# A change to a kernel

A Trainium2 kernel in Tile for eight cores. Each change is traced through the code before it is run; then its result is given, and at the end why.

## The inputs

From the reference program:

~~~python
D_MODEL = 1024
BATCH = 1
SEQ = 1024
DEPTH = 1
D_MIX = D_MODEL
SC_WIDTH = D_MIX // 4
SC_GROUPS = 4
SC_KERNEL = 3
GDN_WIDTH = D_MIX // 2
GDN_HEADS = 4
GDN_HEAD_DIM = GDN_WIDTH // GDN_HEADS
GDN_CONV = 4
GDN_CHUNK = 64
SB_WIDTH = D_MIX - SC_WIDTH - GDN_WIDTH
SB_HEADS = 4
SB_HEAD_DIM = SB_WIDTH // SB_HEADS
SB_BLOCK = 128
D_FF = 256 * ((8 * D_MODEL // 3 + 255) // 256)
FFN_CONV = 3
NORM_EPS = 1e-6
SPLIT_SIZES = (SC_WIDTH, SC_WIDTH, SC_WIDTH,
               GDN_WIDTH, GDN_WIDTH, GDN_WIDTH, GDN_WIDTH, GDN_HEADS, GDN_HEADS,
               SB_WIDTH, SB_WIDTH, SB_WIDTH)
D_IN_PROJ = 3 * SC_WIDTH + 4 * GDN_WIDTH + 2 * GDN_HEADS + 3 * SB_WIDTH
kernel_name = 'hymba_style_conv_gdn_stickbreaking_hybrid'
_drawn_inputs = setup_float32
def setup_float32(seed: int = 0) -> dict:
    key = jax.random.key(0)
    ks = jax.random.split(key, 16)
    f32 = jnp.float32
    nrm = lambda k, shape: jax.random.normal(k, shape, f32)
    dt = jnp.exp(jax.random.uniform(ks[6], (DEPTH, GDN_HEADS), f32, np.log(1e-3), np.log(1e-1)))
    return {
        'x': nrm(ks[0], (BATCH, SEQ, D_MODEL)),
        'w_norm_mix': 1.0 + 0.02 * nrm(ks[1], (DEPTH, D_MODEL)),
        'w_mix_in': nrm(ks[2], (DEPTH, D_MODEL, D_IN_PROJ)) * D_MODEL ** -0.5,
        'w_sconv': nrm(ks[3], (DEPTH, SC_KERNEL, SC_WIDTH)) * SC_KERNEL ** -0.5,
        'w_gdn_conv': nrm(ks[4], (DEPTH, GDN_CONV, 3 * GDN_WIDTH)) * GDN_CONV ** -0.5,
        'gdn_a_log': jnp.log(jax.random.uniform(ks[5], (DEPTH, GDN_HEADS), f32, 1.0, 16.0)),
        'gdn_dt_bias': dt + jnp.log(-jnp.expm1(-dt)),
        'w_gdn_norm': 1.0 + 0.02 * nrm(ks[7], (DEPTH, GDN_HEAD_DIM)),
        'w_mix_out': nrm(ks[8], (DEPTH, D_MIX, D_MODEL)) * D_MIX ** -0.5,
        'w_norm_ffn': 1.0 + 0.02 * nrm(ks[9], (DEPTH, D_MODEL)),
        'w_ffn_up': nrm(ks[10], (DEPTH, D_MODEL, 2 * D_FF)) * D_MODEL ** -0.5,
        'w_ffn_conv': nrm(ks[11], (DEPTH, FFN_CONV, 2 * D_FF)) * FFN_CONV ** -0.5,
        'w_ffn_down': nrm(ks[12], (DEPTH, D_FF, D_MODEL)) * D_FF ** -0.5,
        'w_norm_final': 1.0 + 0.02 * nrm(ks[13], (D_MODEL,)),
    }
def setup_float32(seed=0):
    import zlib
    import numpy as np
    out = dict(_drawn_inputs(seed))
    spreads = {}
    factors = {'w_gdn_norm': 7.349, 'w_norm_ffn': 4.347, 'w_norm_final': 2.742}
    for name, (base, spread) in spreads.items():
        noise = np.random.default_rng([zlib.crc32(name.encode()), seed]).standard_normal(out[name].shape)
        drawn = base * np.exp(spread * noise) if base else spread * noise
        out[name] = __import__('jax').numpy.asarray(drawn.astype(out[name].dtype))
    for name, factor in factors.items():
        out[name] = (out[name] * factor).astype(out[name].dtype)
    return out
def setup_inputs():
    return {k: jnp.asarray(v).astype(jnp.bfloat16) for k, v in setup_float32(0).items()}
~~~

## The kernel

This version passes the check below. Parts that the changes do not touch are left out, as marked.

~~~python
import contextlib
import numpy as np
import ml_dtypes
import concourse.bass as bass
from concourse import mybir
from concourse.libnrt import (
    PhysicalAddress,
    get_dma_mask_from_physical,
    logical_to_physical_core_id,
)
BF = mybir.dt.bfloat16
F32 = mybir.dt.float32
ACTF = mybir.ActivationFunctionType
ALU = mybir.AluOpType
PSUM = bass.MemoryType.PSUM
POOL = mybir.EngineType.Pool
RG = [list(range(8))]
EPS = 1e-6
NEG = -1e30
def input_shard_spec():
    return {"w_ffn_down": (None, None, "hbm")}
def _phys(arm, rank):
    lg = arm.logical - arm.logical % 8 + rank
    return logical_to_physical_core_id(lg, arm.node_id_4, trn_type="TRN2")
def _route(arm, src, dst):
    ps, pd = _phys(arm, src), _phys(arm, dst)
    return PhysicalAddress.from_phys(pd), get_dma_mask_from_physical(ps, pd)
def _exchange(tc, stream, shared, plan, acquire):
    dests = [[d for d, _, _ in plan(r)] for r in range(8)]
    with tc.collective(
        replica_groups=RG, shared_outs=shared, sems=1, stream=stream
    ) as cc:
        (sem,) = cc.sems
        for arm in tc.SwitchCoreId([POOL], n=256):
            me = arm.logical % 8
            if not dests[me]:
                cc.wait_entry_barrier(synchronizes=shared)
            for dst, out_ap, in_ap in plan(me):
                pa, mask = _route(arm, me, dst)
                cc.remote_dma(
                    out_ap,
                    in_ap,
                    remote_sem=sem,
                    pid=pa.pnc,
                    routing_id=pa.rid,
                    dma_engine_mask=mask,
                )
            inc = sum(
                _route(arm, r, me)[1].bit_count()
                for r in range(8)
                for d in dests[r]
                if d == me
            )
            if inc:
                cc.wait_inc(sem, inc, acquire=acquire)
I32 = mybir.dt.int32
SYNC = mybir.DependencyClass.Sync
ORD = {mybir.EngineType.PE, mybir.EngineType.Activation, mybir.EngineType.DVE}
NOSYNC = mybir.DependencyClass.NoSync
def _tables():
    P = 128
    i = np.arange(P)
    ident = np.eye(P)
    ones = np.ones((P, P))
    tri = np.where(i[:, None] >= i[None, :], -1.0, 0.0)
    strict = np.where(i[:, None] > i[None, :], 1.0, 0.0)
    upinc = np.where(i[None, :] >= i[:, None], 1.0, 0.0)
    def blk(n):
        return np.where(i[:, None] // n == i[None, :] // n, 1.0, 0.0)
    b8 = strict * blk(8)
    lv = [strict * (blk(2 * n) - blk(n)) for n in (8, 16, 32, 64)]
    later = np.where(i[None, :] <= i[:, None], NEG, 0.0)
    bf = np.concatenate(
        [ident, -ident, later, -ones, tri, strict, upinc, -b8] + [-m for m in lv], axis=1
    )
    f32 = np.concatenate([ones, upinc], axis=1)
    core = np.zeros((8, P, 16))
    for c in range(8):
        p = c // 2
        core[c, :, 0:3] = np.where(np.arange(3) < p, 0.0, NEG)[None, :]
        core[c, :, 8] = 0.0 if p == 0 else 1.0
    return (
        bf.astype(ml_dtypes.bfloat16),
        f32.astype(np.float32),
        core.astype(np.float32),
    )
def kernel(tc, ins, outs):
    nc = tc.nc
    V, A, G, T, S = nc.vector, nc.scalar, nc.gpsimd, nc.tensor, nc.sync
    bf_np, f32_np, core_np = _tables()
# ... lines 91 to 105 left out
    pid_t = T.partition_id()
    t512 = T.snap((pid_t % 2) * 512)
    t128 = [T.snap(((pid_t + 1) % 2) * 128), T.snap((pid_t % 2) * 128)]
    x_d = ins["x"][0]
    win = ins["w_mix_in"][0].rearrange("(k p) c -> p k c", p=128)
    def dep(later, earlier, cls):
        tc.add_manual_dep(
            later.ins, earlier.ins.name, mybir.DependencyInfo(cls, mybir.DependencyReason.DATA), reason="order"
        )
    with contextlib.ExitStack() as st:
        cp = st.enter_context(tc.tile_pool(name="cp", bufs=1))
        wk2 = st.enter_context(tc.tile_pool(name="wk2", bufs=2))
        cur_pool = [cp]
        def sb(shape, dt, name, pool=None):
            return (pool or cur_pool[0]).tile(shape, dt, name=name)
        chm = tc.tile_pool(name="ch", bufs=1)
        ch = chm.__enter__()
        cur_pool[0] = ch
        e1m = tc.tile_pool(name="e1", bufs=1)
        e1 = e1m.__enter__()
        KV = sb([128, 3, 512], BF, "KV", cp)
        MB = sb([128, 3, 512], BF, "MB", cp)
        YB = sb([128, 4, 128], BF, "YB", cp)
        HO = sb([128, 8, 132], BF, "HO", cp)
        hs = sb([128, 8, 132], BF, "hs", cp)
        HL = sb([128, 2, 16], BF, "HL", cp)
# ... lines 132 to 135 left out
        sx = sb([128, 4], F32, "sx")
        mhalf = sb([128, 8], F32, "mhalf", cp)
# ... lines 138 to 158 left out
        A.dma_start(out=wmix[:], in_=ins["w_norm_mix"][0:1, :].partition_broadcast(128))
        A.dma_start(out=idt[:], in_=bf_d[:, 0:128])
# ... lines 161 to 167 left out
        def wload(name, start, width, dyn):
            t = sb([128, 8, width], BF, "w_" + name, e1)
            S.dma_start(out=t[:], in_=win[:, :, bass.ds(dyn + start, width)])
            return t
# ... lines 172 to 187 left out
        w_sc = [wload(f"sc{j}", 256 * j, 128, s128) for j in range(3)]
        fc = ins["w_ffn_conv"][0]
        S.dma_start(out=rowsB[0:3, :], in_=fc[:, bass.ds(s1408, 1408)])
        S.dma_start(out=rowsB[3:6, :], in_=fc[:, bass.ds(s1408 + 2816, 1408)])
        wgn = sb([128, 128], BF, "wgn")
        S.dma_start(out=wgn[:], in_=ins["w_gdn_norm"][0:1, :].partition_broadcast(128))
        wgh = sb([128, 128], BF, "wgh")
        xo = sb([128, 1024], BF, "xo", cp)
        S.dma_start(out=xo[:], in_=x_d[bass.ds(own_row, 128), :])
        wnf = sb([128, 1024], BF, "wnf", cp)
        wo = sb([128, 8, 1024], BF, "wo", cp)
        wup = [sb([128, 8, 2, 256], BF, f"wup{j}", cp) for j in range(3)]
        def load_after(gate, out, in_):
            d = S.dma_start(out=out, in_=in_)
            dep(d, gate, SYNC)
# ... lines 203 to 205 left out
        def load_wo(gate):
            for i, r0 in enumerate(wo_row[0] + wo_row[1]):
                load_after(gate, wo[:, i, :], wod[bass.ds(r0, 128), :])
        def load_wup(gate, j):
            w = 256 if j < 5 else 128
            for gv in range(2):
                load_after(
                    gate, wup[j][:, :, gv, :], wup_d[:, :, bass.ds(s1408 + gv * 2816 + j * 256, w)]
                )
        tbl = [tb[:, 128 * i : 128 * i + 128] for i in range(12)]
        _, nident, mlater, nones, trin, mstrict, mupinc, mb8 = tbl[:8]
        ident = idt[:]
        mlv = tbl[8:12]
        onesf = tf[:, 0:128]
        utf = tf[:, 128:256]
        def bc4(ap, n=4):
            return ap.unsqueeze(1).broadcast_to([128, n, 128])
        V.tensor_copy(
            MB5[:, :, :, 0:128], ident.unsqueeze(1).unsqueeze(1).broadcast_to([128, 3, 2, 128])
        )
        def rstd(dst, ss, n, scale, eps=EPS, np_=128):
            tmp = wk2.tile([128, 8], F32, name="rtmp")
            V.tensor_scalar(tmp[0:np_, 0:n], ss, scale, eps, ALU.mult, ALU.add)
            G.tensor_tensor(dst, tmp[0:np_, 0:n], mhalf[0:np_, 0:n], ALU.pow)
        pmp = st.enter_context(tc.tile_pool(name="pm", bufs=1, space=PSUM))
        def ps(tag, dt=F32, n=512):
            bufs = {"pj": 2, "g": 4, "sb": 2}[tag]
            return pmp.tile([128, n], dt, name=tag, tag=tag, bufs=bufs)
        def halves(out, in_, first):
            e = (A.copy, V.tensor_copy) if first else (V.tensor_copy, A.copy)
            e[0](out[:, 0], in_[:, 0])
            e[1](out[:, 1], in_[:, 1])
        def warm(lhs, n, tag="pj"):
            o = ps(tag)
            for _ in range(n):
                T.matmul(o[:], lhsT=lhs, rhs=wz[:, 0:512], start=True, stop=True)
        hT = sb([128, 8, 260], BF, "hT", e1)
        scr = sb([128, 1024], BF, "scr", cp)
        xw = [sb([128, 1024], BF, f"xw{b}", e1) for b in range(2)] + [xh]
        dgr = [sb([128, 128], BF, f"dgr{b}", e1) for b in range(3)]
        rx = sb([128, 4], F32, "rx")
        order = tc.manual_schedule(engines=ORD)
        order.__enter__()
        warm(wz[:, 0:128], 24)
        warm(wz[:, bass.ds(t512, 128)], 1)
        A.activation(ea[:], alog[:], ACTF.Exp)
        A.activation(tiny[:, 4:5], tiny[:, 5:6], ACTF.Softplus)
        def spread(b, evs, tag):
            dst = hT[:, :, 4 + 128 * b : 132 + 128 * b]
            for n in range(2):
                tp = ps(tag)
                for k in range(4):
                    kk_ = 4 * n + k
                    T.matmul(
                        tp[:, k * 128 : (k + 1) * 128], lhsT=xw[b][:, kk_ * 128 : (kk_ + 1) * 128],
                        rhs=dgr[b][:], start=True, stop=True,
                    )
                evs[n](dst[:, 4 * n : 4 * n + 4, :], tp[:].rearrange("p (k t) -> p k t", k=4))
        A.activation(scr[:], xt[0][:], ACTF.Square, accum_out=sx[:, 0:1])
        V.tensor_tensor(xw[0][:], xt[0][:], wmix[:], ALU.mult)
        rstd(rx[:, 0:1], sx[:, 0:1], 1, 1.0 / 1024)
        A.activation(scr[:], xt[1][:], ACTF.Square, accum_out=sx[:, 1:2])
        V.tensor_tensor(xw[1][:], xt[1][:], wmix[:], ALU.mult)
        V.tensor_scalar(dgr[0][:], ident, rx[:, 0:1], None, ALU.mult)
        A.activation(scr[0:3, :], xh[0:3, :], ACTF.Square, accum_out=sx[0:3, 2:3])
        rstd(rx[:, 1:2], sx[:, 1:2], 1, 1.0 / 1024)
        V.tensor_tensor(xw[2][0:3, :], xh[0:3, :], wmix[0:3, :], ALU.mult)
        V.tensor_scalar(dgr[1][:], ident, rx[:, 1:2], None, ALU.mult)
        rstd(rx[0:3, 2:3], sx[0:3, 2:3], 1, 1.0 / 1024, np_=3)
        spread(0, (V.tensor_copy, A.copy), "pj")
        V.tensor_scalar(
            dgr[2][0:3, 0:3], ident[0:3, 0:3], rx[0:3, 2:3], tcore[0:3, 8:9], ALU.mult, ALU.mult
        )
        spread(1, (A.copy, V.tensor_copy), "g")
        warm(wz[:, 0:128], 3)
        tp = ps("g")
        tp3 = tp[:, 0:32].rearrange("p (k t) -> p k t", k=8)
        for k in range(8):
            T.matmul(
                tp3[:, k, 0:3], lhsT=xw[2][0:3, k * 128 : (k + 1) * 128], rhs=dgr[2][0:3, 0:3],
                start=True, stop=True,
            )
# ... lines 288 to 291 left out
        for j in range(3):
            for h in range(2):
                T.transpose(tp4[:, j, h, :], rowsA[0:4, j, 128 * h : 128 * h + 128], ident[0:4, 0:4])
        V.tensor_copy(cwg[:], tp4)
        dg = sb([128, 3, 2, 4, 128], BF, "dg", e1)
        def proj(w, c0):
            pj = ps("pj")
            for k in range(8):
                T.matmul(
                    pj[:, 0:259], lhsT=w[:, k, c0 : c0 + 128], rhs=hT[:, k, 1:260],
                    start=(k == 0), stop=(k == 7),
                )
            return pj
        def proj_u(w, h):
            pj = proj(w, 128 * h)
            u = wk2.tile([128, 259], BF, name="u", bufs=4)
            A.copy(u[:], pj[:, 0:259])
            return u
        def conv(cps, j, h, u):
            for k in range(4):
                T.matmul(
                    cps[:, 256 * h : 256 * h + 256], lhsT=dg[:, j, h, k, :], rhs=u[:, k : k + 256],
                    start=(k == 0), stop=(k == 3),
                )
        def diag(e, j, h):
            for k in range(4):
                e.tensor_scalar(dg[:, j, h, k, :], ident, cwg[:, j, h, k : k + 1], None, ALU.mult)
        def sq4(name, bufs=None):
            return ch.tile([128, 4, 128], BF, name=name, bufs=bufs)
        def pair(t, g):
            return t[:, 2 * g : 2 * g + 2, :]
# ... lines 323 to 325 left out
        du, dE = sq4("du"), sq4("dE")
        KVr = sb([128, 4, 256], BF, "KVr")
        nKd = sq4("nKd")
        PT, qe, zw, nET, Bs = (sq4(n) for n in ("PT", "qe", "zw", "nET", "Bs"))
        vT, qT = sq4("vT"), sq4("qT")
        zs = sb([128, 2, 256], BF, "zs")
        YT = sb([128, 2, 4, 128], BF, "YT", cp)
        WU = sb([128, 4, 256], BF, "WU")
        W = WU[:, :, 0:128]
        U = WU[:, :, 128:256]
        MM = sb([128, 2, 2, 128], BF, "MM")
        M0t = sb([128, 2, 128], BF, "M0t")
        mbm = sb([128, 512], BF, "mbm")
        cw = sb([128, 11, 8], F32, "cw", cp)
        c_q = sb([128, 4], F32, "c_q")
        c_q2 = sb([128, 4], F32, "c_q2")
# ... lines 342 to 347 left out
        q1 = sqz[:].rearrange("p (h q) -> p h q", h=2)[:, :, 128:256]
        def i4(t):
            return t[:].rearrange("p (i t) -> p i t", i=4)
        def bcs(ap):
            return ap.unsqueeze(2).broadcast_to([128, 4, 128])
        def acc2(g, terms):
            o = ps("g", F32, 256)
            for c in range(2):
                i = 2 * g + c
                for n, (lhs, rhs) in enumerate(terms):
                    T.matmul(
                        o[:, 128 * c : 128 * c + 128],
                        lhsT=lhs[:, i, :] if lhs.shape[1] == 4 else lhs,
                        rhs=rhs[:, i, :] if rhs.shape[1] == 4 else rhs,
                        start=(n == 0), stop=(n == len(terms) - 1),
                    )
            return o[:].rearrange("p (i t) -> p i t", i=2)
        def ev(n, out, in_):
            (A.copy if n % 2 == 0 else V.tensor_copy)(out, in_)
        def chain():
# ... lines 368 to 370 left out
            for g in range(2):
                ev(g, pair(S2t, g), acc2(g, [(ident, ident), (N, ident)]))
            yield
            for g in range(2):
                ev(g, pair(N2, g), acc2(g, [(nident, N), (S2t, N)]))
                ev(g + 1, pair(N2t, g), acc2(g, [(N, nident), (N, S2t)]))
            V.tensor_tensor(Cl[0][:], L[:], bc4(mlv[0]), ALU.mult)
            yield
            for g in range(2):
                V.tensor_tensor(pair(F4, g), acc2(g, [(N2t, N2)]), bc4(ident, 2), ALU.add)
                ev(0, pair(Yt, g), acc2(g, [(ident, S2t), (N2, S2t)]))
            V.tensor_tensor(Cl[1][:], L[:], bc4(mlv[1]), ALU.mult)
            yield
            for g in range(2):
                ev(g + 1, pair(Xt, g), acc2(g, [(F4, Yt)]))
                ev(g, pair(X, g), acc2(g, [(Yt, F4)]))
            yield
            for l in range(4):
                Z = sq4("Z", 2)
                Xn = sq4("X", 2) if l < 3 else None
                Xtn = sq4("Xt", 2)
                for g in range(2):
                    ev(g, pair(Z, g), acc2(g, [(Cl[l], Xt)]))
                if l < 2:
                    V.tensor_tensor(Cl[l + 2][:], L[:], bc4(mlv[l + 2]), ALU.mult)
                yield
                for g in range(2):
                    V.tensor_tensor(pair(Xtn, g), pair(Xt, g), acc2(g, [(X, Z)]), ALU.add)
                    if l < 3:
                        ev(0, pair(Xn, g), acc2(g, [(ident, X), (Z, X)]))
                X, Xt = Xn, Xtn
                yield
            for a in range(2):
                pw = ps("g")
                for c in range(2):
                    i = 2 * a + c
                    T.matmul(pw[:, 256 * c : 256 * c + 256], lhsT=Xt[:, i, :], rhs=KVr[:, i, :], start=True, stop=True)
                halves(WU[:, 2 * a : 2 * a + 2, :], pw[:].rearrange("p (c t) -> p c t", c=2), a == 0)
            yield
            pm1 = ps("g")
            for h in range(2):
                o = pm1[:, 128 * h : 128 * h + 128]
                T.matmul(o, lhsT=ident, rhs=dE[:, 2 * h, :], start=True, stop=False)
                T.matmul(o, lhsT=nKd[:, 2 * h, :], rhs=W[:, 2 * h, :], start=False, stop=True)
            for h in range(2):
                o = pm1[:, 256 + 128 * h : 384 + 128 * h]
                T.matmul(o, lhsT=ident, rhs=dE[:, 2 * h + 1, :], start=True, stop=False)
                T.matmul(o, lhsT=W[:, 2 * h + 1, :], rhs=nKd[:, 2 * h + 1, :], start=False, stop=True)
            halves(MM[:].rearrange("p a h t -> p a (h t)"), pm1[:].rearrange("p (a t) -> p a t", a=2), True)
            pb = ps("g")
            for i in range(4):
                T.matmul(pb[:, 128 * i : 128 * i + 128], lhsT=nKd[:, i, :], rhs=U[:, i, :], start=True, stop=True)
            halves(
                Bs[:].rearrange("p (a i) t -> p a (i t)", a=2), pb[:].rearrange("p (a t) -> p a t", a=2), False
            )
            yield
            pc = ps("g")
            for h in range(2):
                T.matmul(pc[:, 256 * h : 256 * h + 128], lhsT=MM[:, 0, h, :], rhs=MM[:, 1, h, :], start=True, stop=True)
                o = pc[:, 256 * h + 128 : 256 * h + 256]
                T.matmul(o, lhsT=ident, rhs=Bs[:, 2 * h + 1, :], start=True, stop=False)
                T.matmul(o, lhsT=MM[:, 1, h, :], rhs=Bs[:, 2 * h, :], start=False, stop=True)
            halves(mbm[:].rearrange("p (a t) -> p a t", a=2), pc[:].rearrange("p (a t) -> p a t", a=2), True)
            _exchange(
                tc, "mb", [MB[:]],
                lambda me: [
                    (r, MB[:, me // 2, :], mbm[:]) for r in range(8) if r % 2 == me % 2 and r > me
                ],
                [MB[:]],
            )
            mb_gate = G.tensor_copy(tiny[0:1, 1:2], MB[0:1, 0, 0:1])
            for j in (1, 2):
                load_wup(mb_gate, j)
            load_after(mb_gate, wnf[:], ins["w_norm_ffn"][0:1, :].partition_broadcast(128))
        def hq(ap):
            return ap.rearrange("p (h q) -> p h q", h=2)
        def keys(u):
            return own[:, 0, 1 - u, :] if u < 2 else KVk[:, (7 - u) // 2, 0, (7 - u) % 2, :]
        def vals(u):
            return own[:, 1, 1 - u, :] if u < 2 else KVk[:, (7 - u) // 2, 1, (7 - u) % 2, :]
        def zmm(u, stop):
            z = ps("sb")
            if u < 2:
                full = hq(z[:, 0:256]) if u == 0 else z[:]
                diagonal = full if u == 0 else hq(z[:])[:, :, 0:128]
                T.matmul(full, lhsT=keys(u), rhs=q1 if u == 0 else sqz[:], start=True, stop=False)
                T.matmul(
                    diagonal, lhsT=ident, rhs=mlater.unsqueeze(1).broadcast_to([128, 2, 128]),
                    start=False, stop=stop,
                )
            else:
                T.matmul(z[:], lhsT=keys(u), rhs=sqz[:], start=True, stop=stop)
            return z
        def bias(u):
            return 0.0 if u < 2 else tcore[:, (7 - u) // 2 : (7 - u) // 2 + 1]
        def wid(u):
            return 256 if u == 0 else 512
        rs = [None] * 8
        av_box = []
        def sums(u):
            t = wk2.tile([128, 512], BF, name="rs", bufs=6)
            if u == 1:
                G.tensor_copy(hq(t[:])[:, :, 0:128], hq(sp[:, 1, :])[:, :, 0:128])
                G.tensor_tensor(
                    hq(t[:])[:, :, 128:256], hq(sp[:, 1, :])[:, :, 128:256], hq(sp[:, 0, 0:256]), ALU.add
                )
            else:
                G.tensor_tensor(t[:], rs[u][:], sp[:, u, :], ALU.add)
            rs[u + 1] = t
        def soft(u):
            z = zmm(u, True)
            A.activation(sp[:, u, 0 : wid(u)], z[:, 0 : wid(u)], ACTF.Softplus, bias=bias(u))
            if 1 <= u < 7:
                sums(u)
        def expo(u):
            z = zmm(u, False)
            T.matmul(z[:, 0 : wid(u)], lhsT=trin, rhs=sp[:, u, 0 : wid(u)], start=False, stop=(u == 0))
            if u == 1:
                T.matmul(hq(z[:])[:, :, 128:256], lhsT=nones, rhs=hq(sp[:, 0, 0:256]), start=False, stop=True)
            elif u > 1:
                T.matmul(z[:], lhsT=nones, rhs=rs[u][:], start=False, stop=True)
            at = wk2.tile([128, 512], BF, name="at", bufs=3)
            A.activation(at[:, 0 : wid(u)], z[:, 0 : wid(u)], ACTF.Exp, bias=bias(u))
            return at
        def avmm(u, at):
            if not av_box:
                av_box.append(ps("pj"))
            av = av_box[0]
            for h in range(2):
                n, c = (128, 128) if u == 0 else (256, 0)
                T.matmul(
                    av[64 * h : 64 * h + 64, c : 256], lhsT=vals(u)[:, 64 * h : 64 * h + 64],
                    rhs=at[:, n * h : n * h + n], start=(u == 1), stop=(u == 7), skip_group_check=True,
                )
        def silu2(out, x):
            t = scr[:].bitcast(F32)
            A.activation(t, x, ACTF.Tanh, scale=0.5)
            return lambda: V.scalar_tensor_tensor(out, t, 1.0, x, ALU.add, ALU.mult)
        def filler():
            pv = ps("pj")
# ... lines 511 to 541 left out
            ktp = ps("pj", BF)
# ... lines 543 to 545 left out
            soft(3)
            V.tensor_tensor(KVr[:, :, 0:128], i4(ktp), bcs(s_w[:]), ALU.mult)
            yield
            u2 = proj_u(w_q, 0)
            V.tensor_tensor(nKd[:], i4(ktp), bcs(nekd[:]), ALU.mult)
            for i in range(4):
                G.tensor_scalar(dE[:, i, :], ident, eGC[:, i : i + 1], None, ALU.mult)
            G.tensor_scalar(wgh[:], wgn[:], 0.5, None, ALU.mult)
            soft(4)
            yield
            u3 = proj_u(w_q, 1)
            soft(5)
            V.scalar_tensor_tensor(s_v[:], beta[:], 0.5, rk[:], ALU.mult, ALU.mult)
            yield
            cv = ps("pj")
            conv(cv, 2, 0, u0)
            soft(6)
            yield
            conv(cv, 2, 1, u1)
            soft(7)
            A.activation(tiny[:, 6:7], tiny[:, 5:6], ACTF.Tanh)
            yield
            pz = ps("pj")
            def zproj(b):
                for k in range(8):
                    T.matmul(
                        pz[:, 256 * b : 256 * b + 256], lhsT=hT[:, k, 4 + 128 * b : 132 + 128 * b],
                        rhs=w_z[:, k, :], start=(k == 0), stop=(k == 7),
                    )
            zproj(0)
            late = silu2(vT[:].rearrange("p i t -> p (i t)"), cv[:])
            yield
            late()
            cq = ps("sb")
            conv(cq, 0, 0, u2)
            yield
            conv(cq, 0, 1, u3)
            vtp = ps("pj", BF)
            for i in range(4):
                T.transpose(vtp[:, 128 * i : 128 * i + 128], vT[:, i, :], ident)
            for i in range(4):
                A.mul(KVr[:, i, 128:256], vtp[:, 128 * i : 128 * i + 128], s_v[:, i : i + 1])
            late = silu2(qT[:].rearrange("p i t -> p (i t)"), cq[:])
            yield
            late()
            zproj(1)
            late = silu2(zs[:].rearrange("p b c -> p (b c)"), pz[:])
            yield
            late()
            kq = ps("pj")
            for i in range(4):
                T.matmul(kq[:, 128 * i : 128 * i + 128], lhsT=kT[:, i, :], rhs=qT[:, i, :], start=True, stop=True)
            V.tensor_tensor(PT[:], i4(kq), du[:], ALU.mult)
            V.tensor_tensor(sqk[:, 1], qT[:], qT[:], ALU.mult)
            yield
            scb = sb([128, 256], BF, "scb", e1)
            pj = proj(w_sc[0], 0)
            V.tensor_copy(scb[:], pj[:, 3:259])
            V.tensor_tensor(qe[:], qT[:], eGb[:], ALU.mult)
            yield
            ssq = ps("pj")
            for i in range(4):
                T.matmul(ssq[:, i : i + 1], lhsT=sqk[:, 1, i, :], rhs=nones[:, 0:1], start=True, stop=True)
            scc = sb([128, 259], BF, "scc", e1)
            pj = proj(w_sc[1], 0)
            rstd(c_q[:], ssq[:, 0:4], 4, -1.0, 4.0 * EPS)
            V.tensor_copy(scc[:], pj[:, 0:259])
            yield
            pj = proj(w_sc[2], 0)
            sch = sb([128, 259], BF, "sch", e1)
            V.tensor_tensor(sch[:], pj[:, 0:259], scc[:], ALU.mult)
            yield
            at = {1: expo(1)}
            tp = ps("pj", BF, 1024)
            T.transpose(tp[:, 0:3], rowsS[0:3, :], ident[0:3, 0:3])
            V.tensor_copy(cws[:, 0:3], tp[:, 0:3])
            sco = sb([128, 256], F32, "sco", e1)
            V.tensor_scalar(sco[:], sch[:, 3:259], cws[:, 2:3], None, ALU.mult)
            yield
            at[0] = expo(0)
            for k in (1, 0):
                V.scalar_tensor_tensor(
                    sco[:], sch[:, 1 + k : 257 + k], cws[:, k : k + 1], sco[:], ALU.mult, ALU.add
                )
            V.tensor_tensor(
                YT[:, :, 0, :], sco[:].rearrange("p (b t) -> p b t", b=2),
                scb[:].rearrange("p (b t) -> p b t", b=2), ALU.mult,
            )
            yield
            prev = [1, 0]
            for u in range(2, 8):
# ... lines 637 to 640 left out
                if u == 2:
# ... lines 642 to 644 left out
                    tp = ps("pj", BF, 1024)
                    for j in range(11):
                        T.transpose(tp[:, j * 8 : j * 8 + 6], rowsB[0:6, j * 128 : (j + 1) * 128], ident[0:6, 0:6])
                    V.tensor_copy(cw[:, :, 0:6], tp[:, 0:88].rearrange("p (j c) -> p j c", c=8)[:, :, 0:6])
                yield
            for p in prev:
                avmm(p, at[p])
            V.tensor_copy(YT[:, :, 3, :], av_box[0][:, 0:256].rearrange("p (b t) -> p b t", b=2))
            yield
        for j in (2, 0):
            for h in range(2):
# ... lines 656 to 692 left out
        cps = ps("sb")
# ... lines 694 to 699 left out
        def decay(g):
            for i in (2 * g, 2 * g + 1):
                A.activation(dif[:, i, :], gbc3[:, i, :], ACTF.Abs, bias=ngc[:, i : i + 1])
            A.activation(pair(dsym, g), pair(dif, g), ACTF.Exp, scale=-1.0)
# ... lines 704 to 710 left out
        pj = proj(w_sk, 0)
        decay(1)
        A.copy(kvm[:, 0:256], pj[:, 3:259])
        sqk = sb([128, 2, 4, 128], BF, "sqk")
# ... lines 715 to 726 left out
        A.activation(ekd[:], ekd[:], ACTF.Exp)
        A.activation(eG[:], gc[:], ACTF.Exp)
        A.activation(eGC[:], gcl[:], ACTF.Exp)
        A.activation(tiny[:, 6:7], tiny[:, 5:6], ACTF.Softplus)
        ssp = ps("g")
        for i in range(4):
            T.matmul(ssp[:, i : i + 1], lhsT=sqk[:, 0, i, :], rhs=nones[:, 0:1], start=True, stop=True)
        kk = ps("pj")
        for i in range(4):
            T.matmul(kk[:, 128 * i : 128 * i + 128], lhsT=kT[:, i, :], rhs=kT[:, i, :], start=True, stop=True)
        ssk = sb([128, 4], F32, "ssk")
        V.tensor_scalar(ssk[:], ssp[:, 0:4], -1.0, 4.0 * EPS, ALU.mult, ALU.add)
        s_l = sb([128, 4], F32, "s_l")
        V.reciprocal(s_l[:], ssk[:])
        V.tensor_tensor(s_l[:], s_l[:], beta[:], ALU.mult)
        next(fill)
        rk = sb([128, 4], F32, "rk")
        G.tensor_tensor(rk[:], ssk[:], mhalf[:, 0:4], ALU.pow)
        L = sq4("L")
        N = sq4("N")
# ... lines 747 to 754 left out
        def rest(n):
            for _ in range(n):
                next(fill, None)
        pm0 = ps("g", F32, 256)
        for h in range(2):
            o = pm0[:, 128 * h : 128 * h + 128]
            T.matmul(o, lhsT=ident, rhs=dE[:, 2 * h, :], start=True, stop=False)
            T.matmul(o, lhsT=W[:, 2 * h, :], rhs=nKd[:, 2 * h, :], start=False, stop=True)
        V.tensor_copy(M0t[:].rearrange("p h t -> p (h t)"), pm0[:])
        rest(1)
        pet = ps("g")
        for i in range(4):
            T.matmul(pet[:, 128 * i : 128 * i + 128], lhsT=W[:, i, :], rhs=PT[:, i, :], start=True, stop=True)
        V.tensor_tensor(nET[:], i4(pet), qe[:], ALU.subtract)
        V.tensor_scalar(c_q[:], c_q[:], 128.0 ** -0.5, None, ALU.mult)
        V.tensor_tensor(c_q2[:], c_q[:], c_q[:], ALU.mult)
        rest(2)
        Sst = sb([128, 2, 2, 128], BF, "Sst")
        S2s = sb([128, 2, 128], BF, "S2s")
        cur = MB5[:, 0, :, 128:256]
        for j in (1, 2):
            pss = ps("g")
            for h in range(2):
                T.matmul(pss[:, 128 * h : 128 * h + 128], lhsT=MB5[:, j, h, 0:128], rhs=cur[:, h, :], start=True, stop=True)
            dst = S2s[:] if j == 1 else Sst[:, :, 0, :]
            V.tensor_tensor(dst, pss[:, 0:256].rearrange("p (h c) -> p h c", h=2), MB5[:, j, :, 128:256], ALU.add)
            cur = dst
            rest(1)
        pss = ps("g")
        for h in range(2):
            T.matmul(pss[:, 128 * h : 128 * h + 128], lhsT=M0t[:, h, :], rhs=Sst[:, h, 0, :], start=True, stop=True)
        V.tensor_tensor(
            Sst[:, :, 1, :], pss[:, 0:256].rearrange("p (h c) -> p h c", h=2),
            Bs[:].rearrange("p (h b) c -> p h b c", h=2)[:, :, 0, :], ALU.add,
        )
        rest(1)
        po = ps("g")
        for i in (0, 2, 1, 3):
            T.matmul(po[:, 128 * i : 128 * i + 128], lhsT=PT[:, i, :], rhs=U[:, i, :], start=True, stop=False)
            T.matmul(po[:, 128 * i : 128 * i + 128], lhsT=nET[:, i, :], rhs=Sst[:, i // 2, i % 2, :], start=False, stop=True)
        so = sb([128, 4], F32, "so")
        for i in range(4):
            A.activation(scr[:, 0:128], po[:, 128 * i : 128 * i + 128], ACTF.Square, accum_out=so[:, i : i + 1])
        yg = sq4("yg")
        V.tensor_tensor(
            yg[:].rearrange("p (b h) t -> p h b t", b=2), po[:].rearrange("p (h b t) -> p h b t", h=2, b=2),
            zw[:].rearrange("p (b h) t -> p h b t", b=2), ALU.mult,
        )
        V.tensor_tensor(so[:], so[:], c_q2[:], ALU.mult)
        fo = sb([128, 4], F32, "fo")
        rstd(fo[:], so[:], 4, 1.0 / 128)
        rest(3)
        V.tensor_tensor(fo[:], fo[:], c_q[:], ALU.mult)
        dfo = sq4("dfo")
        tp = ps("g")
        for i in range(4):
            h, b = i // 2, i % 2
            V.tensor_scalar(dfo[:, i, :], ident, fo[:, i : i + 1], None, ALU.mult)
            c = 2 * b + h
            T.matmul(tp[:, 128 * c : 128 * c + 128], lhsT=yg[:, c, :], rhs=dfo[:, i, :], start=True, stop=True)
        tp4 = tp[:].rearrange("p (b h t) -> p b h t", b=2, h=2)
        A.copy(YT[:, 0, 1:3, :], tp4[:, 0])
        A.copy(YT[:, 1, 1:3, :], tp4[:, 1])
        for _ in fill:
            pass
        e1m.__exit__(None, None, None)
        chm.__exit__(None, None, None)
        cur_pool[0] = st.enter_context(tc.tile_pool(name="late", bufs=1, reuse_waits="tile"))
        YTf = YT[:].rearrange("p b a t -> p (b a t)")
        _exchange(
            tc, "y", [YB[:]],
            lambda me: [(me ^ 1, YB[:].rearrange("p a t -> p (a t)"), YT[:, 1 - me % 2].rearrange("p a t -> p (a t)"))],
            [YB[:]],
        )
        wup.append(sb([128, 8, 2, 256], BF, "wup3"))
        wup.append(sb([128, 8, 2, 256], BF, "wup4"))
        y_gate = G.tensor_copy(tiny[0:1, 3:4], YB[0:1, 0, 0:1])
        load_wup(y_gate, 3)
        load_wup(y_gate, 4)
        x2 = sb([128, 1024], F32, "x2", cp)
        r2 = sb([128, 4], F32, "r2")
        xw2 = sb([128, 1024], BF, "xw2")
        pmos = [ps("pj") for n in range(2)]
        for n in range(2):
            sl = slice(512 * n, 512 * n + 512)
            T.matmul(pmos[n][:], lhsT=ident, rhs=xo[:, sl], start=True, stop=False)
            for a in range(4):
                T.matmul(
                    pmos[n][:], lhsT=YTf[:, bass.ds(t512 + 128 * a, 128)], rhs=wo[:, a, sl], start=False, stop=False
                )
        for n in range(2):
            sl = slice(512 * n, 512 * n + 512)
            for a in range(4):
                T.matmul(pmos[n][:], lhsT=YB[:, a, :], rhs=wo[:, 4 + a, sl], start=False, stop=(a == 3))
            A.activation(scr[:, sl], pmos[n][:], ACTF.Square, accum_out=r2[:, n : n + 1])
            V.tensor_tensor(xw2[:, sl], pmos[n][:], wnf[:, sl], ALU.mult)
        warm(YT[:, 0, 1, :], 8, "sb")
        V.tensor_tensor(r2[:, 2:3], r2[:, 0:1], r2[:, 1:2], ALU.add)
        rstd(r2[:, 3:4], r2[:, 2:3], 1, 1.0 / 1024)
        dr2 = sb([128, 128], BF, "dr2")
        V.tensor_scalar(dr2[:], ident, r2[:, 3:4], None, ALU.mult)
        hl = sb([128, 8, 2], BF, "hl")
        for n in range(2):
            tp = ps("g")
            for k in range(4):
                kk_ = 4 * n + k
                T.matmul(
                    tp[:, k * 128 : (k + 1) * 128], lhsT=xw2[:, kk_ * 128 : (kk_ + 1) * 128], rhs=dr2[:],
                    start=True, stop=True,
                )
            tp3 = tp[:].rearrange("p (k t) -> p k t", k=4)
            (A.copy if n == 0 else V.tensor_copy)(hs[:, 4 * n : 4 * n + 4, 2:130], tp3)
        V.tensor_copy(hl[:], hs[:, :, 128:130])
        for n in range(2):
            (A.copy if n == 0 else V.tensor_copy)(x2[:, 512 * n : 512 * n + 512], pmos[n][:])
        hsf = hs[:].rearrange("p k t -> p (k t)")
        hlf = hl[:].rearrange("p k t -> p (k t)")
        HOf = HO[:].rearrange("p k t -> p (k t)")
        def hplan(me):
            if me % 2 == 1:
                out = [(r, HL[:, c, :], hlf) for r, c in ((me + 1, 1), (me + 2, 0)) if r < 8]
                return out + [(me - 1, HOf, hsf)]
            return [(me, HL[:, 0, :], hlf), (me + 1, HL[:, 1, :], hlf), (me + 1, HOf, hsf)]
        _exchange(tc, "h2", [HO[:], HL[:]], hplan, [HO[:], HL[:]])
# ... lines 879 to 883 left out
        def up_own(t):
            j, gv = t // 2, t % 2
            pu = ps("g" if t < 4 or t >= 8 else ("sb" if t < 6 else "pj"))
            for k in range(8):
                T.matmul(
                    pu[:, 132:260], lhsT=wup[j // 2][:, k, gv, 128 * (j % 2) : 128 * (j % 2) + 128],
                    rhs=hs[:, k, 2:130], start=(k == 0), stop=(k == 7),
                )
            ups.append(pu)
# ... lines 893 to 899 left out
        for half in range(2):
            for j0, j1 in ((0, 6), (6, 11)):
                load_after(
                    h_last, wdn[:, 11 * half + j0 : 11 * half + j1, :],
                    wdn_d[bass.ds(dn_row[half] + j0 * 128, (j1 - j0) * 128), :].rearrange("(j p) c -> p j c", p=128),
                )
        load_after(
            h_last, wnl[:],
            ins["w_norm_final"].rearrange("(a d) -> a d", a=1)[:, bass.ds(s512, 512)].partition_broadcast(128),
        )
        X2 = [sb([128, 512], F32, f"X2{b}") for b in range(2)]
# ... lines 911 to 917 left out
        CH = ((0, 4), (4, 8), (8, 10), (10, 11))
        HD = [sb([128, b - a, 256], BF, f"HD{a}") for a, b in CH]
        HP = [sb([128, b - a, 256], BF, f"HP{a}") for a, b in CH]
        OB = [[sb([128, 8, 129], F32, f"OB{b}{q}") for q in range(2)] for b in range(2)]
        OF = [sb([128, 4, 2, 2, 256], BF, f"OF{b}") for b in range(2)]
# ... lines 923 to 929 left out
        for j in range(11):
            gv_sb = []
            for gv in range(2):
# ... lines 933 to 943 left out
                t0 = wk2.tile([128, 2, 128], F32, name=f"t0{gv}")
                A.mul(t0[:], v[:, :, 2:130], cw[:, j, c + 2 : c + 3])
                t1 = wk2.tile([128, 2, 128], F32, name=f"t1{gv}")
                V.scalar_tensor_tensor(t1[:], v[:, :, 1:129], cw[:, j, c + 1 : c + 2], t0[:], ALU.mult, ALU.add)
                t2 = wk2.tile([128, 2, 128], BF, name=f"t2{gv}")
                V.scalar_tensor_tensor(t2[:], v[:, :, 0:128], cw[:, j, c : c + 1], t1[:], ALU.mult, ALU.add)
                gv_sb.append(t2)
            sg = wk2.tile([128, 2, 128], BF, name="sg")
# ... lines 952 to 958 left out
        acc = [[ps("sb" if b == 0 else "pj") for q in range(2)] for b in range(2)]
        def down(b, q, js, src=0, stop=False):
            for j in js:
                ci = next(i for i, (a, c) in enumerate(CH) if a <= j < c)
                hd = (HD, HP)[src][ci]
                off = t128[b if src == 0 else 1 - b]
                T.matmul(
                    acc[b][q][:, 0:256],
                    lhsT=hd[:].rearrange("p j t -> p (j t)")[:, bass.ds(off + 256 * (j - CH[ci][0]), 128)],
                    rhs=wdn[:, 11 * src + j, 256 * q : 256 * q + 256],
                    start=(j == 0 and src == 0), stop=(stop and j == js[-1]),
                )
# ... lines 971 to 992 left out
        OM = [[sb([128, 129], F32, f"OM{b}{q}") for q in range(2)] for b in range(2)]
        ss = [sb([128, 8], F32, f"ss{b}") for b in range(2)]
        def send(b, q):
            sl = slice(256 * q, 256 * q + 256)
            V.tensor_tensor(x3[b][:, sl], X2[b][:, sl], acc[b][q][:, 0:256], ALU.add)
            A.activation(scr[:, sl], x3[b][:, sl], ACTF.Square, accum_out=OM[b][q][:, 128:129])
            V.tensor_tensor(OM[b][q][:, 0:128].bitcast(BF), x3[b][:, sl], wnl[:, sl], ALU.mult)
            _exchange(
                tc, f"o{b}{q}", [OB[b][q][:]],
                lambda me: [(0, OB[b][q][:, me, :], OM[b][q][:])] if me else [],
                [OB[b][q][:]],
            )
# ... lines 1005 to 1032 left out
~~~

## The check

Each version is built for the chip and then run in the instruction-level simulator with its race detector on. The run must end, and the outputs must be finite and agree with the reference within bounds. A version can fail by a data race, a semaphore race, a deadlock, NaN or inf, wrong values, a read of memory that it has not written, or a refusal by the build. The simulator fills memory that was never written with NaN and refuses most reads of bytes that still belong to an earlier tile. Tile gives a tile its slot at its first write; tiles of one tag take their slots in the order in which the code first writes them, while other ready work may be reordered; a deadlock over slots is found when the kernel is built. The race detector takes semaphore waits and drains, with what follows from them, as order. Queue order serves between TensorE's matmuls and transposes, except in the row-tile case below; on another engine it does not order a compute instruction's write after an earlier compute instruction's read, whatever the distance. It also counts as data races, when nothing orders them, two engines on one PSUM bank and 32-partition quadrant, reads included; two matmuls from different row tiles of one tiling mode into one bank and quadrant; and two Pool instructions in which different Q7 cores both read or both write the same 16 partitions, the cores being counted from each operand's start partition. A wait on an engine's compute instruction covers its earlier compute instructions. Most reads of SBUF or PSUM bytes last written under another tensor's name are refused, padding included.

## Change 1, to the kernel above

~~~diff
--- before.py
+++ after.py
@@ -78,7 +78,7 @@
     for c in range(8):
         p = c // 2
         core[c, :, 0:3] = np.where(np.arange(3) < p, 0.0, NEG)[None, :]
-        core[c, :, 8] = 0.0 if p == 0 else 1.0
+        core[c, :, 8] = 0.0 if p == 0 else 32.0
     return (
         bf.astype(ml_dtypes.bfloat16),
         f32.astype(np.float32),
@@ -227,6 +227,8 @@
             tmp = wk2.tile([128, 8], F32, name="rtmp")
             V.tensor_scalar(tmp[0:np_, 0:n], ss, scale, eps, ALU.mult, ALU.add)
             G.tensor_tensor(dst, tmp[0:np_, 0:n], mhalf[0:np_, 0:n], ALU.pow)
+        def rsq(dst, ss, add, n=1, np_=128):
+            G.tensor_scalar(dst, ss, add, -0.5, ALU.add, ALU.pow)
         pmp = st.enter_context(tc.tile_pool(name="pm", bufs=1, space=PSUM))
         def ps(tag, dt=F32, n=512):
             bufs = {"pj": 2, "g": 4, "sb": 2}[tag]
@@ -263,15 +265,15 @@
                 evs[n](dst[:, 4 * n : 4 * n + 4, :], tp[:].rearrange("p (k t) -> p k t", k=4))
         A.activation(scr[:], xt[0][:], ACTF.Square, accum_out=sx[:, 0:1])
         V.tensor_tensor(xw[0][:], xt[0][:], wmix[:], ALU.mult)
-        rstd(rx[:, 0:1], sx[:, 0:1], 1, 1.0 / 1024)
+        rsq(rx[:, 0:1], sx[:, 0:1], 1024 * EPS)
         A.activation(scr[:], xt[1][:], ACTF.Square, accum_out=sx[:, 1:2])
         V.tensor_tensor(xw[1][:], xt[1][:], wmix[:], ALU.mult)
-        V.tensor_scalar(dgr[0][:], ident, rx[:, 0:1], None, ALU.mult)
+        V.tensor_scalar(dgr[0][:], ident, rx[:, 0:1], 32.0, ALU.mult, ALU.mult)
         A.activation(scr[0:3, :], xh[0:3, :], ACTF.Square, accum_out=sx[0:3, 2:3])
-        rstd(rx[:, 1:2], sx[:, 1:2], 1, 1.0 / 1024)
+        rsq(rx[:, 1:2], sx[:, 1:2], 1024 * EPS)
         V.tensor_tensor(xw[2][0:3, :], xh[0:3, :], wmix[0:3, :], ALU.mult)
-        V.tensor_scalar(dgr[1][:], ident, rx[:, 1:2], None, ALU.mult)
-        rstd(rx[0:3, 2:3], sx[0:3, 2:3], 1, 1.0 / 1024, np_=3)
+        V.tensor_scalar(dgr[1][:], ident, rx[:, 1:2], 32.0, ALU.mult, ALU.mult)
+        rsq(rx[0:3, 2:3], sx[0:3, 2:3], 1024 * EPS, np_=3)
         spread(0, (V.tensor_copy, A.copy), "pj")
         V.tensor_scalar(
             dgr[2][0:3, 0:3], ident[0:3, 0:3], rx[0:3, 2:3], tcore[0:3, 8:9], ALU.mult, ALU.mult
@@ -405,32 +407,31 @@
                 for c in range(2):
                     i = 2 * a + c
                     T.matmul(pw[:, 256 * c : 256 * c + 256], lhsT=Xt[:, i, :], rhs=KVr[:, i, :], start=True, stop=True)
-                halves(WU[:, 2 * a : 2 * a + 2, :], pw[:].rearrange("p (c t) -> p c t", c=2), a == 0)
-            yield
-            pm1 = ps("g")
+                ev(a, WU[:, 2 * a : 2 * a + 2, :], pw[:].rearrange("p (c t) -> p c t", c=2))
+            yield
+            for a in range(2):
+                pm1 = ps("g", F32, 256)
+                for h in range(2):
+                    o, i = pm1[:, 128 * h : 128 * h + 128], 2 * h + a
+                    w = (nKd[:, i, :], W[:, i, :])
+                    T.matmul(o, lhsT=ident, rhs=dE[:, i, :], start=True, stop=False)
+                    T.matmul(o, lhsT=w[a], rhs=w[1 - a], start=False, stop=True)
+                ev(a, MM[:, a].rearrange("p h t -> p (h t)"), pm1[:])
+            for a in range(2):
+                pb = ps("g", F32, 256)
+                for c in range(2):
+                    T.matmul(
+                        pb[:, 128 * c : 128 * c + 128], lhsT=nKd[:, 2 * a + c, :], rhs=U[:, 2 * a + c, :],
+                        start=True, stop=True,
+                    )
+                ev(a, Bs[:, 2 * a : 2 * a + 2, :].rearrange("p i t -> p (i t)"), pb[:])
+            yield
             for h in range(2):
-                o = pm1[:, 128 * h : 128 * h + 128]
-                T.matmul(o, lhsT=ident, rhs=dE[:, 2 * h, :], start=True, stop=False)
-                T.matmul(o, lhsT=nKd[:, 2 * h, :], rhs=W[:, 2 * h, :], start=False, stop=True)
-            for h in range(2):
-                o = pm1[:, 256 + 128 * h : 384 + 128 * h]
-                T.matmul(o, lhsT=ident, rhs=dE[:, 2 * h + 1, :], start=True, stop=False)
-                T.matmul(o, lhsT=W[:, 2 * h + 1, :], rhs=nKd[:, 2 * h + 1, :], start=False, stop=True)
-            halves(MM[:].rearrange("p a h t -> p a (h t)"), pm1[:].rearrange("p (a t) -> p a t", a=2), True)
-            pb = ps("g")
-            for i in range(4):
-                T.matmul(pb[:, 128 * i : 128 * i + 128], lhsT=nKd[:, i, :], rhs=U[:, i, :], start=True, stop=True)
-            halves(
-                Bs[:].rearrange("p (a i) t -> p a (i t)", a=2), pb[:].rearrange("p (a t) -> p a t", a=2), False
-            )
-            yield
-            pc = ps("g")
-            for h in range(2):
-                T.matmul(pc[:, 256 * h : 256 * h + 128], lhsT=MM[:, 0, h, :], rhs=MM[:, 1, h, :], start=True, stop=True)
-                o = pc[:, 256 * h + 128 : 256 * h + 256]
-                T.matmul(o, lhsT=ident, rhs=Bs[:, 2 * h + 1, :], start=True, stop=False)
-                T.matmul(o, lhsT=MM[:, 1, h, :], rhs=Bs[:, 2 * h, :], start=False, stop=True)
-            halves(mbm[:].rearrange("p (a t) -> p a t", a=2), pc[:].rearrange("p (a t) -> p a t", a=2), True)
+                pc = ps("g", F32, 256)
+                T.matmul(pc[:, 0:128], lhsT=MM[:, 0, h, :], rhs=MM[:, 1, h, :], start=True, stop=True)
+                T.matmul(pc[:, 128:256], lhsT=ident, rhs=Bs[:, 2 * h + 1, :], start=True, stop=False)
+                T.matmul(pc[:, 128:256], lhsT=MM[:, 1, h, :], rhs=Bs[:, 2 * h, :], start=False, stop=True)
+                ev(h, mbm[:, 256 * h : 256 * h + 256], pc[:])
             _exchange(
                 tc, "mb", [MB[:]],
                 lambda me: [
@@ -585,32 +586,32 @@
                 T.transpose(vtp[:, 128 * i : 128 * i + 128], vT[:, i, :], ident)
             for i in range(4):
                 A.mul(KVr[:, i, 128:256], vtp[:, 128 * i : 128 * i + 128], s_v[:, i : i + 1])
+            yield
             late = silu2(qT[:].rearrange("p i t -> p (i t)"), cq[:])
+            zproj(1)
             yield
             late()
-            zproj(1)
             late = silu2(zs[:].rearrange("p b c -> p (b c)"), pz[:])
             yield
-            late()
             kq = ps("pj")
             for i in range(4):
                 T.matmul(kq[:, 128 * i : 128 * i + 128], lhsT=kT[:, i, :], rhs=qT[:, i, :], start=True, stop=True)
-            V.tensor_tensor(PT[:], i4(kq), du[:], ALU.mult)
-            V.tensor_tensor(sqk[:, 1], qT[:], qT[:], ALU.mult)
-            yield
+            late()
             scb = sb([128, 256], BF, "scb", e1)
             pj = proj(w_sc[0], 0)
-            V.tensor_copy(scb[:], pj[:, 3:259])
+            A.copy(scb[:], pj[:, 3:259])
+            yield
+            V.tensor_tensor(sqk[:, 1], qT[:], qT[:], ALU.mult)
+            V.tensor_tensor(PT[:], i4(kq), du[:], ALU.mult)
             V.tensor_tensor(qe[:], qT[:], eGb[:], ALU.mult)
+            scc = sb([128, 259], BF, "scc", e1)
+            pj = proj(w_sc[1], 0)
+            A.copy(scc[:], pj[:, 0:259])
             yield
             ssq = ps("pj")
             for i in range(4):
                 T.matmul(ssq[:, i : i + 1], lhsT=sqk[:, 1, i, :], rhs=nones[:, 0:1], start=True, stop=True)
-            scc = sb([128, 259], BF, "scc", e1)
-            pj = proj(w_sc[1], 0)
             rstd(c_q[:], ssq[:, 0:4], 4, -1.0, 4.0 * EPS)
-            V.tensor_copy(scc[:], pj[:, 0:259])
-            yield
             pj = proj(w_sc[2], 0)
             sch = sb([128, 259], BF, "sch", e1)
             V.tensor_tensor(sch[:], pj[:, 0:259], scc[:], ALU.mult)
@@ -766,8 +767,6 @@
         for i in range(4):
             T.matmul(pet[:, 128 * i : 128 * i + 128], lhsT=W[:, i, :], rhs=PT[:, i, :], start=True, stop=True)
         V.tensor_tensor(nET[:], i4(pet), qe[:], ALU.subtract)
-        V.tensor_scalar(c_q[:], c_q[:], 128.0 ** -0.5, None, ALU.mult)
-        V.tensor_tensor(c_q2[:], c_q[:], c_q[:], ALU.mult)
         rest(2)
         Sst = sb([128, 2, 2, 128], BF, "Sst")
         S2s = sb([128, 2, 128], BF, "S2s")
@@ -788,6 +787,8 @@
             Bs[:].rearrange("p (h b) c -> p h b c", h=2)[:, :, 0, :], ALU.add,
         )
         rest(1)
+        V.tensor_scalar(c_q[:], c_q[:], 128.0 ** -0.5, None, ALU.mult)
+        V.tensor_tensor(c_q2[:], c_q[:], c_q[:], ALU.mult)
         po = ps("g")
         for i in (0, 2, 1, 3):
             T.matmul(po[:, 128 * i : 128 * i + 128], lhsT=PT[:, i, :], rhs=U[:, i, :], start=True, stop=False)
@@ -802,9 +803,9 @@
         )
         V.tensor_tensor(so[:], so[:], c_q2[:], ALU.mult)
         fo = sb([128, 4], F32, "fo")
-        rstd(fo[:], so[:], 4, 1.0 / 128)
+        rsq(fo[:], so[:], 128 * EPS, 4)
         rest(3)
-        V.tensor_tensor(fo[:], fo[:], c_q[:], ALU.mult)
+        V.scalar_tensor_tensor(fo[:], fo[:], 128.0 ** 0.5, c_q[:], ALU.mult, ALU.mult)
         dfo = sq4("dfo")
         tp = ps("g")
         for i in range(4):
@@ -832,27 +833,31 @@
         load_wup(y_gate, 3)
         load_wup(y_gate, 4)
         x2 = sb([128, 1024], F32, "x2", cp)
-        r2 = sb([128, 4], F32, "r2")
+        r2 = sb([128, 6], F32, "r2")
         xw2 = sb([128, 1024], BF, "xw2")
-        pmos = [ps("pj") for n in range(2)]
-        for n in range(2):
-            sl = slice(512 * n, 512 * n + 512)
-            T.matmul(pmos[n][:], lhsT=ident, rhs=xo[:, sl], start=True, stop=False)
+        pmos = [ps("pj" if n < 2 else "sb") for n in range(4)]
+        for n in range(4):
+            sl = slice(256 * n, 256 * n + 256)
+            T.matmul(pmos[n][:, 0:256], lhsT=ident, rhs=xo[:, sl], start=True, stop=False)
             for a in range(4):
                 T.matmul(
-                    pmos[n][:], lhsT=YTf[:, bass.ds(t512 + 128 * a, 128)], rhs=wo[:, a, sl], start=False, stop=False
-                )
-        for n in range(2):
-            sl = slice(512 * n, 512 * n + 512)
+                    pmos[n][:, 0:256], lhsT=YTf[:, bass.ds(t512 + 128 * a, 128)], rhs=wo[:, a, sl],
+                    start=False, stop=False,
+                )
+        for n in range(4):
+            sl = slice(256 * n, 256 * n + 256)
             for a in range(4):
-                T.matmul(pmos[n][:], lhsT=YB[:, a, :], rhs=wo[:, 4 + a, sl], start=False, stop=(a == 3))
-            A.activation(scr[:, sl], pmos[n][:], ACTF.Square, accum_out=r2[:, n : n + 1])
-            V.tensor_tensor(xw2[:, sl], pmos[n][:], wnf[:, sl], ALU.mult)
-        warm(YT[:, 0, 1, :], 8, "sb")
-        V.tensor_tensor(r2[:, 2:3], r2[:, 0:1], r2[:, 1:2], ALU.add)
-        rstd(r2[:, 3:4], r2[:, 2:3], 1, 1.0 / 1024)
+                T.matmul(pmos[n][:, 0:256], lhsT=YB[:, a, :], rhs=wo[:, 4 + a, sl], start=False, stop=(a == 3))
+            A.activation(scr[:, sl], pmos[n][:, 0:256], ACTF.Square, accum_out=r2[:, n : n + 1])
+            if n == 1:
+                V.tensor_scalar(r2[:, 4:5], r2[:, 0:1], r2[:, 1:2], 1024 * EPS, ALU.add, ALU.add)
+            if n == 2:
+                V.tensor_tensor(r2[:, 4:5], r2[:, 4:5], r2[:, 2:3], ALU.add)
+            V.tensor_tensor(xw2[:, sl], pmos[n][:, 0:256], wnf[:, sl], ALU.mult)
+        rsq(r2[:, 5:6], r2[:, 3:4], r2[:, 4:5])
+        warm(YT[:, 0, 1, :], 7, "g")
         dr2 = sb([128, 128], BF, "dr2")
-        V.tensor_scalar(dr2[:], ident, r2[:, 3:4], None, ALU.mult)
+        V.tensor_scalar(dr2[:], ident, r2[:, 5:6], 32.0, ALU.mult, ALU.mult)
         hl = sb([128, 8, 2], BF, "hl")
         for n in range(2):
             tp = ps("g")
@@ -865,8 +870,8 @@
             tp3 = tp[:].rearrange("p (k t) -> p k t", k=4)
             (A.copy if n == 0 else V.tensor_copy)(hs[:, 4 * n : 4 * n + 4, 2:130], tp3)
         V.tensor_copy(hl[:], hs[:, :, 128:130])
-        for n in range(2):
-            (A.copy if n == 0 else V.tensor_copy)(x2[:, 512 * n : 512 * n + 512], pmos[n][:])
+        for n in range(4):
+            ev(n, x2[:, 256 * n : 256 * n + 256], pmos[n][:, 0:256])
         hsf = hs[:].rearrange("p k t -> p (k t)")
         hlf = hl[:].rearrange("p k t -> p (k t)")
         HOf = HO[:].rearrange("p k t -> p (k t)")
~~~

### Trace

1. Hunks in order.
   - `core[c, :, 8]`: 1.0 becomes 32.0 for p > 0.
   - New `rsq`: one Pool `tensor_scalar` (add, pow -0.5), with `n` and `np_` unused.
   - Prologue: three `rstd` become `rsq` on `sx`/`rx`; `dgr[0]`, `dgr[1]` gain a factor of 32.0.
   - `chain` tail: `WU` evacuated by one engine per `pw`; `pm1`, `pb`, `pc` split into 256-wide "g" tiles; `MM`, `Bs`, `mbm` written by `ev`.
   - `filler`: a yield moves; `zproj(1)`, both `late()`, `kq`, `PT`, `sqk[:, 1]`, `qe`, `scb`, `scc`, `ssq` are rearranged over "pj".
   - `c_q` scaling and `c_q2` move later.
   - `fo`: `rsq`, then a multiply by 128.0 ** 0.5.
   - `r2` becomes [128, 6]; `pmos` becomes four tiles (pj, pj, sb, sb); `warm` goes to "g"; `x2` is copied in four parts.

2. Scale of `rsq`. (ss + 1024e)^-0.5 × 32 equals (ss/1024 + e)^-0.5, so `dgr[0]` and `dgr[1]` keep their values. For `dgr[2]`, `rx[0:3, 2:3]` is multiplied by `tcore[0:3, 8:9]`, now 32 for p > 0 and 0 for p = 0, which supplies the same factor. Is column 8 read elsewhere as a 0/1 mask? The printed readers of `tcore` are `bias(u)`, whose index (7-u)//2 runs 2,2,1,1,0,0 for u = 2..7, and `dgr[2]`. Lines 288-291 and 879-883 are left out; nothing printed shows another reader.

3. Operands of `rsq`. All are SBUF fp32; Pool never sees PSUM here (`sx`, `so`, `r2`). A pointer scalar with an immediate occurs only in the call `rsq(r2[:, 5:6], r2[:, 3:4], r2[:, 4:5])`; Pool already takes pointer scalars in the `dE` loop, and already runs `ALU.pow` in tensor form. Whether the builder accepts pow in Pool's `tensor_scalar` is not settled by any printed line; the Trainium skill does not say. The bases are sums of squares plus a positive constant, so no NaN. All operands start at partition 0, so every Q7 core keeps its own 16 partitions, including the 3-row call. The removed V step took waits on ACT with it; the Pool instruction now reads `sx[:, 0:1]`, and Tile draws that read-after-write from the access itself. `dgr` on V reads `rx` from Pool, as before.

4. Chain tail values. a = 0: i = 0, 2, lhsT = nKd, rhs = W, into `MM[:, 0, h]`. a = 1: i = 1, 3, `w[1]` = W as lhsT, `w[0]` = nKd as rhs, into `MM[:, 1, h]`. Both match the removed lines. `pb` for a = 1 covers i = 2, 3 into `Bs[:, 2:4]`. `pc` for h fills `mbm[:, 256h : 256h+256]`, product first and bias second, as before. `WU` takes [128, 2, 256] from `pw` viewed as (c, t).

5. Banks of the tail. Every "g" tile is padded to one bank, four slots. Per step the tiles are two `pw`; then `pm1`, `pm1`, `pb`, `pb`; then two `pc`. Within a tile each group is finished (`stop=True`) before the next `start=True`. Could the start of the second group clear the first? It clears has_written bits over the bank, not the data, as the Trainium skill's PSUM page puts it, and the first group takes no more matmuls. One engine reads each tile, so ACT and DVE do not meet there.

6. Filler step count. Label the yields from the one after `KVr[:, i, 128:256]` as h.
   - Before: h (KVr, silu qT), i (late qT, zproj(1), silu zs), j (late zs, kq, PT, sqk), k (scb, qe), l (ssq, scc, c_q), m (sch).
   - After: h (KVr), i (silu qT, zproj(1)), j (late qT, silu zs), k (kq, late zs, scb), l (sqk, PT, qe, scc), m (ssq, c_q, sch).

   The number of yields is equal, and the chain still has its two yields in the tail. Later segments therefore keep their positions.

7. Are `PT` and `qe`, now in l, written before `pet` and `nET` read them? The driver loop (lines 747-754) is left out, but the earlier version read `c_q` directly after `nET`, with no `rest` between, and wrote it in l. Its passing read there places l before that point, and `pet` stands between that `c_q` read and the preceding `rest(1)` with no `next`. So l has been issued before `pet`. The advance count is unchanged, so `PT` and `qe` precede their readers.

8. `c_q` is now one segment later, in m. Its scaling moved past `rest(2)`, two loop `rest(1)` and one more `rest(1)`: five steps of margin against one needed. `so` × `c_q2` and the `fo` product both follow the scaling. `fo`: (so + 128e)^-0.5 × 128^0.5 equals the former (so/128 + e)^-0.5.

9. `scr` under `silu2`. Its fp32 view is one buffer. i writes it for qT, j begins with `late()` and then writes it for zs, k reads it in `late()`. The printed code between has no other `scr` writer, and chain's printed lines write none. `late` is called before being rebound each time.

10. "pj" slots, two of them. First-write order: cv, pz, vtp, kq, scb's pj, scc's pj, ssq, sch's pj. pz is held from zproj(0) until `late()` in k, and kq is now first written before that `late()`. vtp is freed by the four `A.mul` in h, so kq can take that slot. Were kq to wait for pz instead, is there a cycle? pz's release needs V `late()`, which needs the ACT Tanh of j, which needs zproj(1) of i; V and ACT entries before `late()` depend on PE work before kq only. No cycle. scb's projection then needs pz's slot, freed by `late()`, which precedes it. scc's projection in l needs scb's (ACT copy in k) or kq's (V `PT` in l, ahead of it). ssq and sch follow with V/ACT readers that do not wait on later PE work.

11. cq holds one "sb" slot from g until `late()` in j. The `soft` calls ended at soft(7) before cq; `expo(1)` comes later. Closed.

12. `zs` is complete one segment later, in k. Its consumer producing `zw` is in left-out lines; the printed segments i to m contain no reader, and filler's only left-out lines afterwards are inside the u loop.

13. Output projection. n = 0..3: `sl` = 0:256 … 768:1024, each in its own bank, columns 0:256. All four groups stay open, but in four different banks, so no `first_mm` clears another group's bits. Slots: the two "pj" are free after av, the two "sb" after the last `expo`; the filler is exhausted before. Nothing else needs "sb" until `up_own(4)`, since `warm` moved to "g". The x2 copies that free all four come before `up_own` in program order and need no later PE result: they trail `hs`, which needs `tp` in "g", where warm and two `tp` take three of four.

14. `r2`: ACT fills columns 0..3. At n = 1, column 4 = r0 + r1 + 1024e; at n = 2, r2 is added; `rsq` adds r3. Each column is written before it is read, and 5:6 is Pool's output, read by `dr2` with 32.0. ACT and DVE both read `pmos[n]`; that same-bank pair is serialized by Tile's bank tracking. `ev(n, x2…)` covers 1024 columns in four copies. `r2` grows by 8 bytes, negligible.

15. Weighing. No printed line yields a fault. The riskiest new access is the read of `PT` by `pet`, closed by the former `c_q` read pinning segment l before it. Remaining doubt: acceptance of pow in Pool's `tensor_scalar`, and an unseen use of `tcore` column 8. The forecast is that the version passes.

Verdict before the run: it passes the check (chance of passing: 80 in 100).

### Result

The version was refused by the build.

~~~text
AssertionError: tensor_scalar on nc.gpsimd: op0=add and op1=pow must each be one of bypass, add, subtract, mult, max, min, is_equal, is_gt, is_ge, is_le, is_lt, the Pool engine's TENSOR_SCALAR op set (neuron-cc: NCC_IXCG966 "Instruction engine check failed (Pool)"; a bit-vector op pair is a Vector-engine-only form there, NCC_IBIR766). not_equal and the bit-vector ops run on nc.vector.tensor_scalar; divide, pow, mod and abs_max on neither engine's tensor_scalar
~~~

## Trying a fix

The message refuses a `tensor_scalar` on `nc.gpsimd` with op0=add and op1=pow. Only the new `rsq` issues that pair: `G.tensor_scalar(dst, ss, add, -0.5, ALU.add, ALU.pow)`. Its first call, on `sx[:, 0:1]`, meets the assertion; the other four would meet it too. Step 3 left this acceptance as a doubt. Moving the instruction to V is no cure, as the message excludes pow from `tensor_scalar` on both engines. A repair can supply the power through the tensor form that `rstd` already uses with `mhalf`, and the add through an allowed op. Mending the body of `rsq` covers all five calls, keeps their scale factors, and keeps both steps on Pool, as the change intended. No other printed `tensor_scalar` uses pow.

~~~diff
--- before.py
+++ after.py
@@ -229,5 +229,7 @@
             G.tensor_tensor(dst, tmp[0:np_, 0:n], mhalf[0:np_, 0:n], ALU.pow)
         def rsq(dst, ss, add, n=1, np_=128):
-            G.tensor_scalar(dst, ss, add, -0.5, ALU.add, ALU.pow)
+            tmp = wk2.tile([128, 8], F32, name="rtmp")
+            G.tensor_scalar(tmp[0:np_, 0:n], ss, add, None, ALU.add)
+            G.tensor_tensor(dst, tmp[0:np_, 0:n], mhalf[0:np_, 0:n], ALU.pow)
         pmp = st.enter_context(tc.tile_pool(name="pm", bufs=1, space=PSUM))
         def ps(tag, dt=F32, n=512):
~~~

Pool now runs add alone, which the message lists, and then pow in the form `rstd` uses. The name `rtmp` adds no slots or space; each slot is released by a Pool pow that waits on no later tile of the tag. Shapes match through `n` and `np_`, 4 columns for `fo` and 3 rows for the halo. The main risk is a fault in the filler or the slots that the early build refusal hid; the trace found none there. Chance of passing: 80 in 100.

The patched version passed the check.

The run confirms that a Pool add followed by the tensor form of pow builds, and that the rest of the change passes with it; the patched version was not run on a chip. The patch cures the fault for the check. It gives up the single-instruction `rsq` and the helper's freedom from a temporary, but keeps Vector out of it. The rearranged hunks passed only together, so none is proven alone.

## Why change 1 failed

The rule that decides is the builder's, and it is known from the message: each op of an instruction must be in the op set of that instruction form on that engine. That an op runs in another form proves nothing. Before the change, `rstd` kept within it: Vector did the multiply and add, and Pool took the power as `tensor_tensor`, with the exponent read from `mhalf`.

On a chip. The build refuses this version, so no program exists and nothing reaches a chip.

The trace in hindsight. Step 3 reached the right line and the right question, but supported the line with "already runs `ALU.pow` in tensor form", which concerns another instruction. Step 15 then kept acceptance as a remaining doubt at 80 percent. Its sentence "No printed line yields a fault" was false, and it ranked the read of `PT` as the riskiest access.

The printed code gave a strong sign. `rstd` spends a separate instruction, a temporary and the constant tile `mhalf` to reach `G.tensor_tensor(..., ALU.pow)`, and the printed Pool `tensor_scalar` calls of the passing kernel (`dE`, `wgh`) use only `ALU.mult`. That does not prove a refusal, but it was reason to put the chance lower.

Step 7 holds: with the driver loop left out, the old read of `c_q` places segment l before `pet`, and the passing run of the patched version is consistent with it.

To carry over. When a change moves an ALU op into another instruction form on the same engine, such as pow from Pool's `tensor_tensor` into its `tensor_scalar`, check that the op is in that instruction's own set; on Pool and Vector alike, `tensor_scalar` takes no pow.
